# A change to a kernel

A Trainium2 kernel in Tile. Each change is traced through the code before it is run; then its result is given, and at the end why.

## The inputs

From the reference program:

~~~python
D_MODEL = 1024
BATCH = 1
SEQ = 512
DEPTH = 2
GRID_W = 64
CTX_LEN = 256
HEAD_DIM = 64
GROUP_W = D_MODEL // 4
N_HEADS = GROUP_W // HEAD_DIM
N_KV_HEADS = N_HEADS // 2
GQ = N_HEADS // N_KV_HEADS
KV_W = N_KV_HEADS * HEAD_DIM
IN_W = 5 * GROUP_W + 2 * (GROUP_W + 2 * KV_W)
SHORT_CONV = 3
CONF_CONV = 31
WINDOW = 128
Q_BLOCK = 128
N_EXPERTS = 16
EXPERT_FF = D_MODEL
CAPACITY_FACTOR = 2
ROPE_THETA = 10000.0
EPS = 1e-6
DEPTH_2 = 1
GDN_HEADS = 4
GDN_HEAD_DIM = 128
GDN_WIDTH = GDN_HEADS * GDN_HEAD_DIM
CONV_WIDTH = 4
CHUNK = 64
SWA_HEADS = 8
SWA_HEAD_DIM = 64
SWA_WIDTH = SWA_HEADS * SWA_HEAD_DIM
DILATED_CONFIGS = ((128, 1), (512, 4), (2048, 16))
BAND_BLOCK = 128
MIX_WIDTH = GDN_WIDTH + SWA_WIDTH
IN_SIZES = (3 * GDN_WIDTH, GDN_WIDTH, GDN_HEADS, GDN_HEADS, SWA_WIDTH, SWA_WIDTH, SWA_WIDTH)
IN_COLS = sum(IN_SIZES)
IN_SPLITS = tuple(int(c) for c in np.cumsum(IN_SIZES)[:-1])
D_FF = 2816
FFN_CONV_WIDTH = 3
RMS_EPS = 1e-6
L2_EPS = 1e-6
def setup_inputs(seed=0):
    out = dict(first_inputs(seed))
    for name, value in second_inputs(seed + 1).items():
        if name != "x":
            out[name + "_2"] = value
    return out
def setup_inputs(seed=0):
    import zlib
    import numpy as np
    out = dict(_drawn_inputs(seed))
    spreads = {}
    factors = {'ada_b': 2.932,
     'norm1_g': 6.313,
     'norm2_g': 6.537,
     'conv_b_b': 64.0,
     'conv_ln_g': 200.0,
     'conv_ln_b': 200.0,
     'sink': 8.0,
     'q_norm_g': 57.565,
     'k_norm_g': 179.969,
     'final_g': 4.461,
     'ln1_2': 3.564,
     'gdn_norm_2': 6.349,
     'ln2_2': 11.122,
     'ln_f_2': 21.485}
    for name, (base, spread) in spreads.items():
        noise = np.random.default_rng([zlib.crc32(name.encode()), seed]).standard_normal(out[name].shape)
        drawn = base * np.exp(spread * noise) if base else spread * noise
        out[name] = __import__('jax').numpy.asarray(drawn.astype(out[name].dtype))
    for name, factor in factors.items():
        out[name] = (out[name] * factor).astype(out[name].dtype)
    return out
~~~

## The kernel

This version passes the check below. Parts that the changes do not touch are left out, as marked.

~~~python
import math
from contextlib import ExitStack, nullcontext
import numpy as np
import concourse.bass as bass
import concourse.tile as tile
from concourse import mybir
F32 = mybir.dt.float32
F32R = mybir.dt.float32r
I32 = mybir.dt.int32
U32 = mybir.dt.uint32
AF = mybir.ActivationFunctionType
OP = mybir.AluOpType
# ... lines 13 to 18 left out
def _tables():
# ... lines 20 to 41 left out
    inv = (f(10000.0) ** (-np.arange(16, dtype=f) / f(16))).astype(f)
    ar = row[:, None] * inv
    ac = col[:, None] * inv
# ... lines 45 to 82 left out
def run_all(*gens):
    live = [[0.0, i, g, 1.0 / n] for i, (g, n) in enumerate(gens)]
    while live:
        x = min(live)
        try:
            next(x[2])
            x[0] += x[3]
        except StopIteration:
            live.remove(x)
def dense_part(g, n):
    for _ in range(n):
        next(g)
        yield
def steps(g, n):
    for _ in range(n):
        if next(g, g) is g:
            return
        yield
# ... lines 101 to 103 left out
def main_kernel(ctx, tc, I, out, stop=None, dbg=None, manual=False):
    nc = tc.nc
    V, A, T, G, SY = nc.vector, nc.scalar, nc.tensor, nc.gpsimd, nc.sync
    if manual:
        ctx.enter_context(tc.manual_schedule())
    def pool(es, name, bufs=1, side="left", space=None):
        kw = {} if space is None else dict(space=space)
        if space is None:
            kw["side"] = side
        return es.enter_context(tc.tile_pool(name=name, bufs=bufs, reuse_waits="tile", **kw))
    cst = pool(ctx, "cst")
    wp = pool(ctx, "wp", 5)
    raws = {}
# ... lines 117 to 122 stand in the diff
    stA = cst.tile([128, 768], F32)
    stB = []
    tab = cst.tile([128, 148], F32)
    cols = cst.tile([128, 4, 128], F32)
    M = [cst.tile([128, 48, 2], F32, name=f"mod{l}") for l in range(2)]
    s2 = cst.tile([128, 8, 32], F32)
    sinkb = cst.tile([128, 8], F32)
    nsink = cst.tile([128, 8], F32)
    ones = cst.tile([128, 128], F32)
    eps = cst.tile([128, 1], F32)
    nsc = cst.tile([128, 1], F32)
# ... lines 134 to 141 stand in the diff
                         .rearrange("(k p) c -> p k c", p=128))
            raws["ada", l, b, hf] = r
    tabL = []
    def tb(n):
        o, w = OFF1[n]
# ... lines 147 to 151 left out
    entry = ExitStack()
    ent = pool(entry, "ent", side="right")
# ... lines 154 to 169 left out
    ada_load(0, 0, ada0[:, 0])
    A.dma_start(xin, I["x"][0].rearrange("(t p) d -> p t d", p=128))
    ada_load(0, 1, ada0[:, 1])
    A.dma_start(cin, I["ctx"][0].rearrange("(t p) d -> p t d", p=128))
    ada_load(0, 2, ada0[:, 2])
    ada_load(0, 3, ada0[:, 3])
# ... lines 176 to 197 left out
    def sq_add(pl, dst, src, n, first, scale=1.0):
        if first:
            A.activation(dst, src, AF.Square, scale=scale)
        else:
            t = pl.tile([128, 512], F32, name="sq")
# ... lines 203 to 215 left out
                         start=(i == 0), stop=(i == len(accs) - 1))
        return st[:, 0:2 * nt:2]
    def bcast_cols(ps, r, t0, n):
        for t in range(n):
            T.transpose(ps[:, t * 128:(t + 1) * 128], r[:, t0 + t:t0 + t + 1].to_broadcast([128, 128]), ident)
# ... lines 221 to 228 stand in the diff
                for i in range(2):
# ... lines 230 to 235 stand in the diff
            p = psp.tile([128, 512], F32, name="misc")
            for j in range(4):
                T.transpose(p[:, 128 * j:128 * j + 128], sb[:, 128 * j:128 * j + 128], ident)
            mm = M[l][:, 4 * b:4 * b + 4, :]
            V.tensor_reduce(mm, p.rearrange("p (j q s) -> p j s q", j=4, q=4)[:, :, 0:2, :], axis=AX.X, op=OP.add)
            V.tensor_tensor(mm, mm, cols[:, g, o + 48 * l + 4 * b:o + 48 * l + 4 * b + 4, None].to_broadcast([128, 4, 2]),
                            op=OP.add)
            yield
    if True:
        with ExitStack() as e0:
            ep = pool(e0, "entp", 2, space=bass.MemoryType.PSUM)
            sqp = pool(e0, "sqe", 4)
            class PE_:
                def tile(self, shape, dt, name, bufs=None):
                    return ep.tile(shape, dt, name="tp", bufs=4)
# ... lines 251 to 258 left out
            ga = ada_gen(0, (0, 1, 2, 3), sqp, pse)
# ... lines 260 to 276 left out
            drain(ga)
        entry.close()
        def norm1(l, srcs, hh, hl, sqp, psp):
# ... lines 280 to 283 left out
            for s, (x, n) in enumerate(srcs):
                o = 512 * s
                with (tc.high_priority(offset=150) if l == 1 and s == 0 else nullcontext()):
# ... lines 287 to 289 left out
                    for k in range(8):
                        t1 = sqp.tile([128, 512], F32, name="sq")
                        V.scalar_tensor_tensor(t1[:, :n], x[:, k, :], a1[:, k, s:s + 1], rb[:, :n], op0=OP.mult, op1=OP.mult)
                        A.activation(hh[:, k, o:o + n], t1[:, :n], AF.Identity, bias=M[l][:, k, s:s + 1])
                        V.scalar_tensor_tensor(hl[:, k, o:o + n], t1[:, :n], M[l][:, k, s:s + 1],
                                               hh[:, k, o:o + n].bitcast(F32), op0=OP.add, op1=OP.subtract)
        def dense(units, hh, hl, dw, dps, la=3):
# ... lines 297 to 301 left out
            def split(i):
                if i < len(units):
                    nk = units[i][4] if len(units[i]) > 3 else 8
                    hi[i] = []
                    for a in range(0, nk, 4):
                        n = min(4, nk - a)
                        wh = dw.tile([128, 4, 128], F32R, name="wh")
                        wl = dw.tile([128, 4, 128], F32R, name="wl")
                        A.activation(wh[:, :n], raw[i][:, a:a + n], AF.Copy)
                        G.tensor_tensor(wl[:, :n], raw[i][:, a:a + n], wh[:, :n].bitcast(F32), op=OP.subtract)
                        hi[i].append((wh, wl))
# ... lines 313 to 316 left out
            for i, u in enumerate(units):
# ... lines 318 to 321 left out
                ws = hi.pop(i)
# ... lines 323 to 328 left out
                for k in range(nk):
                    wh, wl = ws[k // 4]
                    for w, h in ((wh, hh), (wh, hl), (wl, hh)):
# ... lines 332 to 336 left out
                    if k == 3:
                        yield
                yield
# ... lines 340 to 342 left out
                yield
        def colload(src, c0, n=128):
            def f(raw):
                SY.dma_start(raw[:, :, 0:n], src[:, c0:c0 + n].rearrange("(k p) c -> p k c", p=128))
            return f
        def colload2(src, ca, cb):
            def f(raw):
                for h, c in enumerate((ca, cb)):
# ... lines 351 to 357 stand in the diff
            for i, (s, n, mask) in enumerate(segs):
                if mask is not None:
                    ms = P[:, o:o + n]
                    V.tensor_tensor_reduce(out=ms, in0=s[:, :n], in1=mask, op0=OP.add, op1=OP.max,
                                           scale=1.0, scalar=NEG, accum_out=sm[:, i:i + 1])
                    ins.append(ms)
                else:
                    V.tensor_reduce(sm[:, i:i + 1], s[:, :n], axis=AX.X, op=OP.max)
                    ins.append(s[:, :n])
# ... lines 367 to 374 left out
            for i, (s, n, _) in enumerate(segs):
                A.activation(P[:, o:o + n], ins[i], AF.Exp, bias=nb, scale=scale, accum_out=sm[:, 4 + i:5 + i])
# ... lines 377 to 388 left out
            V.tensor_scalar(P[:, :o], P[:, :o], sm[:, 8:9], None, op0=OP.mult)
            return P, o
        def attend(ap, aps, groups, pw=768):
            items = []
            for gr in groups:
                st = {}
                for bi, n in enumerate(gr[1]):
                    items.append((gr, st, bi, n))
            Ps, PTs = {}, {}
            def scores(i, g):
                hd, n = items[i][0][0][g], items[i][3]
                segs = []
                for kT, w, mask in hd["segs"](n):
                    s = aps.tile([128, 512], F32, name="s")
                    T.matmul(s[:, :w], lhsT=hd["q"](n), rhs=kT, start=True, stop=True)
                    segs.append((s, w, mask))
                Ps[i, g] = softmax_rows(ap, segs, pw, hd["scale"](n), hd["nscale"](n), hd["sink"], hd["nsink"])
            def turn(i, g):
                P, w = Ps.pop((i, g))
                nt = w // 128
                PT = []
                for a in range(0, nt, 4):
                    e = min(nt, a + 4)
                    pt = aps.tile([128, 512], F32, name="pt")
                    for t in range(a, e):
                        T.transpose(pt[:, (t - a) * 128:(t - a + 1) * 128], P[:, t * 128:(t + 1) * 128], ident)
                    pb = ap.tile([128, 512], F32, name="PT", bufs=4)
# ... lines 416 to 419 left out
                    PT.append(pb)
# ... lines 421 to 435 left out
            for i in range(len(items) + 1):
                for g in range(2):
                    if i < len(items):
                        scores(i, g)
                        yield
                    if i > 0:
                        turn(i - 1, g)
                        yield
                if i > 0:
                    values(i - 1)
                    yield
        class Psum:
            def __init__(self, pl, bufs, alias={}):
                self.pl, self.bufs, self.alias = pl, bufs, alias
            def tile(self, shape, dt, name, bufs=None):
                name = self.alias.get(name, name)
                return self.pl.tile(shape, dt, name=name, bufs=self.bufs[name])
        def layer(l):
            has = l == 0
            NT = 768 if has else 512
            w_in = I["w_in"][l]
            srcs_kv = [(xT, 512), (xcT, 256)]
            with ExitStack() as es, ExitStack() as er:
                hlp = pool(es, "hlp")
                dw = pool(es, "dw", 3)
                sqp = pool(es, "sqp", 5)
                dp = pool(er, "dp", side="right")
                ap = pool(er, "ap", 2, side="right")
                ps = pool(es, "ps", space=bass.MemoryType.PSUM)
                psp = Psum(ps, {"px": 3, "s": 2, "pt": 1, "misc": 1, "y": 1}, {"pc": "px"})
                hh = hlp.tile([128, 8, 768], F32R)
                hl = hlp.tile([128, 8, 768], F32R)
                norm1(l, srcs_kv, hh, hl, sqp, psp)
                tabl = dp.tile([128, TAB1.shape[1] - 148], F32)
                G.dma_start(tabl, I["tab1"][:, 148:])
                tabL.append(tabl)
# ... lines 472 to 480 left out
                def rope(q, dst):
                    qs = sqp.tile([128, 512], F32, name="sq")
# ... lines 483 to 486 left out
                def ev_rope(dst):
                    def f(px, pc):
                        q = sqp.tile([128, 512], F32, name="sq")
# ... lines 490 to 494 left out
                def head_stats(px, pc, name):
                    nt = 6 if pc is not None else 4
                    sq = [sqp.tile([128, 512], F32, name="sq")]
                    A.activation(sq[0], px, AF.Square)
                    if pc is not None:
                        sq.append(sqp.tile([128, 512], F32, name="sq"))
                        A.activation(sq[1][:, :256], pc, AF.Square)
                    st = psp.tile([128, 512], F32, name="misc")
                    for t in range(nt):
                        T.matmul(st[:, 2 * t:2 * t + 2], lhsT=sq[t // 4][:, (t % 4) * 128:(t % 4 + 1) * 128], rhs=tb("hsel"),
# ... lines 505 to 508 left out
                def ev_dk(px, pc):
# ... lines 510 to 513 left out
                    for i, (p_, t0, n) in enumerate(((px, 0, 4), (pc, 4, 2))):
                        w = n * 128
                        k0 = sqp.tile([128, 512], F32, name="sq")
                        A.activation(k0[:, :w], p_, AF.Copy, scale=kn)
                        rx = sqp.tile([128, 512], F32, name="sq")
# ... lines 519 to 528 left out
                def ev_dq(j):
                    def f(px, pc):
# ... lines 531 to 536 left out
                        q = sqp.tile([128, 512], F32, name="sq")
# ... lines 538 to 542 left out
                def ev_v(dst):
                    def f(px, pc):
                        for p_, t0, n in ((px, 0, 4), (pc, 4, 2)):
                            vt = sqp.tile([128, 512], F32, name="sq")
# ... lines 547 to 555 left out
                ub = dp.tile([128, 2, PW + (PWC if has else 0)], F32)
# ... lines 557 to 569 left out
                def conv31():
                    acc = yT[:, 2:4, :]
                    cb = col("cb")
                    for j in range(2):
                        for o, n, b in ((0, 512, 0), (512, 256, PW))[:2 if has else 1]:
                            for t in range(31):
# ... lines 576 to 583 left out
                                if t % 4 == 3:
                                    yield
                            yield
                    for o, n in ((0, 512), (512, 256))[:2 if has else 1]:
# ... lines 588 to 593 left out
                        yield
                        sq = []
                        for j in range(2):
                            t = sqp.tile([128, 512], F32, name="sq")
                            A.activation(t[:, :n], acc[:, j, o:o + n], AF.Square)
                            sq.append(t)
                        st = psp.tile([128, 512], F32, name="misc")
                        nt = n // 128
                        for t in range(nt):
                            for j in range(2):
                                T.matmul(st[:, 2 * t:2 * t + 2], lhsT=sq[j][:, t * 128:(t + 1) * 128], rhs=ones[:, 0:2],
# ... lines 605 to 609 left out
                        yield
# ... lines 611 to 617 left out
                        yield
                acs = sgm
                uo = {0: 1, 1: 1 + 512 + 2}
                def mk_ua():
                    uab["t"] = dp.tile([128, 2, 514 + (258 if has else 0)], F32, name="ub")
# ... lines 623 to 630 left out
                def ev_ah(j):
                    def f(px, pc):
# ... lines 633 to 639 left out
                        for o, n, b in ((0, 512, 0), (512, 256, 514))[:2 if has else 1]:
# ... lines 641 to 661 left out
                u_kv = [unit("c_k", ev_rope(kTc), 768), unit("d_k", ev_dk, 768),
                        unit("c_v", ev_v(vC), 768), unit("d_v", ev_v(vD), 768)]
                u_q = [qunit("c_q", ev_rope(qC[:, j]), j) for j in range(2)] + \
                      [qunit("d_q", ev_dq(j), j) for j in range(2)]
                u_b = [unit("b_g", ev_bg(j), j=j) for j in range(2)] + [unit("b_v", ev_bv(j), j=j) for j in range(2)]
                u_a = [unit("a_c", ev_ac(j), j=j) for j in range(2)] + [unit("a_h", ev_ah(j), j=j) for j in range(2)] + \
# ... lines 668 to 670 left out
                def att_gen():
                    groups = []
                    for kv in range(2):
                        pr = slice(64 * kv, 64 * kv + 64)
                        hs = []
                        for g in range(2):
                            h = kv * 2 + g
                            def segs(n, pr=pr):
                                if n >= 4:
                                    return [(kTc[pr, 512:768], 256, None)]
                                a, b = max(0, n - 1), min(3, n + 1)
                                m0 = (a - n + 1) * 128
                                w = (b - a + 1) * 128
                                return [(kTc[pr, a * 128:(b + 1) * 128], w, tb("wmask")[:, m0:m0 + w]),
                                        (kTc[pr, 512:768], 256, None)]
                            def vs(n, pr=pr):
                                a, b = max(0, n - 1), min(3, n + 1)
                                ts = [4, 5] if n >= 4 else list(range(a, b + 1)) + [4, 5]
                                return [vC[:, t, pr] for t in ts]
                            hs.append(dict(q=q_of(qC, kv, g), segs=segs, v=vs, scale=lambda n: 0.125,
                                           nscale=lambda n: nsc[:, 0:1],
                                           sink=sinkb[:, 4 * l + h:4 * l + h + 1], nsink=nsink[:, 4 * l + h:4 * l + h + 1]))
                        groups.append((hs, tuple(range(4)), yT[:, 4 + kv, 0:512], 512))
                        if has:
                            groups.append((hs, (4, 5), yT[:, 4 + kv, 512:768], 256))
                        hs = []
                        for g in range(2):
                            def segs(n, pr=pr):
                                if n >= 4:
                                    return [(kTd[pr, 512:768], 256, None)]
                                return [(kTd[pr, 0:512], 512, None), (kTd[pr, 512:768], 256, None)]
                            def vs(n, pr=pr):
                                return [vD[:, t, pr] for t in ([4, 5] if n >= 4 else range(6))]
                            hs.append(dict(q=q_of(qD, kv, g), segs=segs, v=vs,
                                           scale=lambda n, kv=kv, g=g: rq[:, g, n, kv:kv + 1],
                                           nscale=lambda n, kv=kv, g=g: nrq[:, g, n, kv:kv + 1], sink=None, nsink=None))
                        groups.append((hs, tuple(range(4)), yT[:, 6 + kv, 0:512], 512))
                        if has:
                            groups.append((hs, (4, 5), yT[:, 6 + kv, 512:768], 256))
                    yield from attend(ap, psp, groups)
                def rest():
                    yield
                ga = iter(())
                if has:
                    def ada_rest():
# ... lines 716 to 730 stand in the diff
                        V.scalar_tensor_tensor(xT[:, m, :], px, M[l][:, 16 + m, 0:1], xT[:, m, :], op0=OP.mult, op1=OP.add)
                        sq_add(sqp, stA[:, 0:512], xT[:, m, :], 512, m == 0)
                        if pc is not None:
                            V.scalar_tensor_tensor(xcT[:, m, :], pc, M[l][:, 16 + m, 1:2], xcT[:, m, :],
                                                   op0=OP.mult, op1=OP.add)
                            sq_add(sqp, stA[:, 512:768], xcT[:, m, :], 256, m == 0)
                    return f
                drain(dense([(colload(I["w_out"][l], 128 * m), ev_o(m), NT) for m in range(8)], hh, hl, dw, psp))
                return rwp
        def experts(l, rwpA, nA, nB):
            has = l == 0
            NT = 768 if has else 512
            NTT = NT // 128
            srcs = [(xT, 512), (xcT, 256)][:2 if has else 1]
            seq = []
            for e in range(17):
                if e < 16:
                    seq.append(("g", e))
                if e > 0:
                    seq.append(("d", e - 1))
                if e < 16:
                    seq.append(("u", e))
# ... lines 753 to 758 left out
            def wload(n):
                for _ in range(n):
# ... lines 761 to 767 left out
                    elif k == "A":
                        r = rwpA.tile([128, 1024], F32, name="rawA", bufs=nA)
                    else:
                        r = rwpB[0].tile([128, 1024], F32, name="rawB", bufs=nB)
# ... lines 772 to 775 left out
            with ExitStack() as es:
# ... lines 777 to 785 left out
                with ExitStack() as e2:
# ... lines 787 to 799 left out
                    for s, (x, n) in enumerate(srcs):
# ... lines 801 to 803 left out
                        for k in range(8):
                            t1 = sqp.tile([128, 512], F32, name="sq")
# ... lines 806 to 828 left out
                    if has:
                        V.tensor_tensor(cmb[:, 0:2, 32:48], af[:, 4:6], sm[:, 4:6, None].to_broadcast([128, 2, 16]), op=OP.mult)
                    NP = 48 if has else 16
# ... lines 832 to 836 left out
                    for t in range(NTT):
                        ht = sqp.tile([128, 1024], F32, name="ht", bufs=2)
                        for hf in range(2):
                            p = psp.tile([128, 512], F32, name="misc")
                            for k in range(4):
                                T.transpose(p[:, k * 128:(k + 1) * 128], h2[:, hf * 4 + k, t * 128:(t + 1) * 128], ident)
                            A.activation(ht[:, hf * 512:(hf + 1) * 512], p, AF.Copy)
# ... lines 844 to 854 left out
                    if has:
                        V.memset(tg, 0.0)
                        V.memset(ti, 0.0)
                    for dst, src in ((tg, vals), (ti, idx)):
                        V.tensor_copy(dst[0:16].rearrange("p (r c) -> p r c", r=2), src[0:16, None, :].to_broadcast([16, 2, 64]))
                        if has:
# ... lines 861 to 867 left out
                    if has:
# ... lines 869 to 873 left out
                for hf in range(2):
                    V.tensor_copy(tA[0:64, hf, :], tok[0:64, hf:16:2])
                    V.tensor_copy(tA[64:128, hf, :], tok[64:128, 1 - hf:16:2])
                if has:
# ... lines 878 to 882 left out
                NX = 96 if has else 64
# ... lines 884 to 896 left out
                def xpose(e):
                    if e >= 16:
                        return
                    x = xg.pop(e)
                    xt = sp.tile([128, 8, NX], F32, name="xt")
                    for hf in range(2):
                        p = ps.tile([128, 512], F32, name="tr", bufs=2)
                        for k in range(4):
                            T.transpose(p[:, k * NX:(k + 1) * NX], x[:, (hf * 4 + k) * 128:(hf * 4 + k + 1) * 128],
                                        ident[:NX, :NX])
                        A.activation(xt[:, hf * 4:hf * 4 + 4, :].rearrange("p k c -> p (k c)"), p[:, :4 * NX], AF.Copy)
                    xsT[e] = xt
                def prod(px, pc, e, u, w, lx, lc, first, last):
                    for g in range(2):
                        hf = g ^ (e % 2)
                        T.matmul(px[64 * g:64 * g + 64, :], lhsT=lx(u), rhs=w[:, 512 * hf:512 * hf + 512],
                                 start=first, stop=last)
                    if has:
# ... lines 915 to 920 left out
                Y = {}
                def run_gu(w, e, mid):
                    px = ps.tile([128, 512], F32, name=("ax" if w == "g" else "ux"))
                    pc = ps.tile([128, 256], F32, name=("ac" if w == "g" else "uc")) if has else None
                    xt = xsT[e]
                    for u in range(8):
                        r = wt.pop((w, e, u))
# ... lines 928 to 933 left out
                def act(e):
                    ax, ac = acc.pop(("g", e))
                    sa = sp.tile([128, NX * 8], F32, name="sa")
                    A.activation(sa[:, 0:512], ax, AF.Silu)
                    if has:
                        A.activation(sa[:, 512:768], ac, AF.Silu)
                    acc["s", e] = sa
                def mul(e):
                    ux, uc = acc.pop(("u", e))
                    sa = acc["s", e]
                    V.tensor_tensor(sa[:, 0:512], ux, sa[:, 0:512], op=OP.mult)
                    if has:
                        V.tensor_tensor(sa[:, 512:768], uc, sa[:, 512:768], op=OP.mult)
                def hpose(e):
                    sa = acc.pop(("s", e))
                    h = sp.tile([128, NX // 16, 128], F32, name="hT")
                    p = ps.tile([128, 512], F32, name="tr", bufs=2)
# ... lines 951 to 953 left out
                    if has:
                        p = ps.tile([128, 512], F32, name="tr", bufs=2)
# ... lines 956 to 959 left out
                def down(e):
                    px = ps.tile([128, 512], F32, name="yx")
                    pc = ps.tile([128, 256], F32, name="yc") if has else None
                    h = hT.pop(e)
                    def lx(kt):
                        hf, j = divmod(kt, 4)
                        g = hf ^ (e % 2)
# ... lines 967 to 971 left out
                    for u in range(8):
                        r = wt.pop(("d", e, u))
                        prod(px, pc, e, u, r, lx, lc, u == 0, u == 7)
                        wload(1)
                    if e % 4 == 0:
                        Y["x", 0] = sp.tile([128, 2, 2, 512], F32R, name="Yx", bufs=2)
                        Y["x", 1] = sp.tile([128, 2, 2, 512], F32R, name="Yx", bufs=2)
                        if has:
                            Y["c"] = sp.tile([128, 2, 4, 256], F32R, name="Yc", bufs=1)
                    y = Y["x", (e % 4) // 2]
                    for g in range(2):
                        hf = g ^ (e % 2)
                        pr = slice(64 * g, 64 * g + 64)
                        gc = gcol[pr, e:e + 1]
                        A.activation(y[pr, 0, hf, :], px[pr, :], AF.Copy, scale=gc)
                        V.scalar_tensor_tensor(y[pr, 1, hf, :], px[pr, :], gc, y[pr, 0, hf, :].bitcast(F32),
                                               op0=OP.mult, op1=OP.subtract)
                    if has:
                        y = Y["c"]
                        for g in range(4):
                            q = (g - e) % 4
                            pr = slice(32 * g, 32 * g + 32)
# ... lines 994 to 997 left out
                def onehots(qd, pr):
                    ohs = []
                    for hf in range(2):
                        oh = sp.tile([128, 512], F32R, name="oh", bufs=4)
                        V.tensor_scalar(oh, iota, tA[:, hf, 2 * qd + pr:2 * qd + pr + 1], None, op0=OP.is_equal)
                        ohs.append(oh)
                    return ohs
                def scatter_x(qd, prs, last=False):
                    ohs = {pr: onehots(qd, pr) for pr in prs}
                    for m in range(8):
                        hf, c = divmod(m, 4)
                        p = ps.tile([128, 512], F32, name="tr", bufs=2)
                        n = 0
                        for pr in prs:
                            for hl_ in range(2):
                                T.matmul(p, lhsT=Y["x", pr][:, hl_, hf, c * 128:(c + 1) * 128], rhs=ohs[pr][hf],
# ... lines 1014 to 1016 left out
                        if last:
                            sq_add(sp, stA[:, 0:512], xT[:, m, :], 512, m == 0)
                            if not has:
                                sq_add(sp, stB[0], xT[:, m, :], 512, m == 0, scale=col("fg")[:, m:m + 1])
                def scatter_c(qd, last=False):
                    for q in range(4):
                        oh = sp.tile([128, 256], F32R, name="ohc", bufs=2)
                        V.tensor_scalar(oh, iota[:, :256], tC[:, q, qd:qd + 1], None, op0=OP.is_equal)
                        for c in range(2):
                            m = 2 * q + c
                            p = ps.tile([128, 512], F32, name="tr", bufs=2)
                            for hl_ in range(2):
                                T.matmul(p[:, :256], lhsT=Y["c"][:, hl_, q, c * 128:(c + 1) * 128], rhs=oh,
# ... lines 1030 to 1034 left out
                def scatter(qd):
                    scatter_x(qd, (0, 1))
                    if has:
# ... lines 1038 to 1041 left out
                for e in range(17):
# ... lines 1043 to 1049 left out
                    if e < 16:
                        mid = [lambda: xpose(e + 1)]
                        if e > 0 and e % 4 == 0:
                            mid.append(lambda: scatter(e // 4 - 1))
                        run_gu("u", e, mid)
                        mul(e)
                        gather(e + 2)
                    if e == 14:
                        scatter_x(3, (0,))
                scatter_x(3, (1,), last=True)
# ... lines 1060 to 1066 stand in the diff
                e1 = es.enter_context(ExitStack())
                sqp = pool(e1, "sqp3", W2)
                ps = pool(es, "ps2", 1, space=bass.MemoryType.PSUM)
                psp = Psum(ps, {"px": 2, "s": 1, "pt": 1, "g": 2, "misc": 1, "y": 1})
                psg = Psum(ps, {"g": 2}, {"misc": "g"})
                hh = f2.tile([128, 8, 512], F32R)
                hl = f2.tile([128, 8, 512], F32R)
                r1 = roots(sqp, tok_sums(psp, [stA], 4), 4, 1.0 / 1024)
                q1 = sqp.tile([128, 8], F32, name="q1", bufs=2)
# ... lines 1076 to 1081 stand in the diff
                bcast_cols(rb2, r2, 0, 4)
                def to_parts(t1, k):
                    A.activation(hh[:, k, :], t1, AF.Copy)
                    V.tensor_tensor(hl[:, k, :], t1, hh[:, k, :].bitcast(F32), op=OP.subtract)
                for k in range(8):
                    V.scalar_tensor_tensor(xT[:, k, :], xT[:, k, :], col("fg")[:, k:k + 1], rb1, op0=OP.mult, op1=OP.mult)
                    t1 = sqp.tile([128, 512], F32, name="sq")
# ... lines 1089 to 1091 left out
                with e1:
# ... lines 1093 to 1111 left out
                    for k in range(8):
                        for w, h in ((wbh, hh), (wbh, hl), (wbl, hh)):
                            T.matmul(pb[0:8, :], lhsT=w[:, k, :], rhs=h[:, k, :], start=(n == 0), stop=(n == 23))
                            n += 1
                    baT = sqp.tile([8, 512], F32, name="sq")
# ... lines 1117 to 1158 left out
                    def conv4(px, j):
                        t = sqp.tile([128, 512], F32, name="sq")
# ... lines 1161 to 1165 left out
                    def ev_qk(j):
                        def f(px, pc):
# ... lines 1168 to 1170 left out
                            sq = sqp.tile([128, 512], F32, name="sq")
                            V.tensor_tensor(sq, dst, dst, op=OP.mult)
                            st = psp.tile([128, 512], F32, name="misc")
                            for t_ in range(4):
                                T.matmul(st[:, 2 * t_:2 * t_ + 2], lhsT=sq[:, t_ * 128:(t_ + 1) * 128], rhs=ones[:, 0:2],
# ... lines 1176 to 1195 left out
                        return (colload(w_in, c0), ev, 512)
                    drain(dense([u(512 + 128 * j, ev_qk(4 + j)) for j in range(4)] +
                                [u(128 * j, ev_qk(j)) for j in range(4)] +
                                [u(1024 + 128 * j, ev_vv(8 + j)) for j in range(4)], hh, hl, dw, psp))
                    def hb(m):
# ... lines 1201 to 1215 stand in the diff
                            A.activation(d, d, AF.Exp)
                            D.append(d)
                        pk = psg.tile([128, 512], F32, name="misc")
                        pq = psg.tile([128, 512], F32, name="misc")
                        for h in range(4):
                            T.matmul(pk[:, h * 128:(h + 1) * 128], lhsT=qk[:, 4 + h, cs], rhs=qk[:, 4 + h, cs], start=True, stop=True)
                            T.matmul(pq[:, h * 128:(h + 1) * 128], lhsT=qk[:, 4 + h, cs], rhs=qk[:, h, cs], start=True, stop=True)
                        AT = sqp.tile([128, 4, 128], F32, name="AT", bufs=2)
                        V.tensor_tensor(flat(AT), pk, flat(D[0]), op=OP.mult)
                        Aq = sqp.tile([128, 4, 128], F32, name="Aq", bufs=2)
# ... lines 1226 to 1245 stand in the diff
                                T.matmul(p[:, h * 128:(h + 1) * 128], lhsT=P1[:, h, :], rhs=Y[:, h, :], start=True, stop=True)
                            if lv < 6:
                                p2 = psg.tile([128, 512], F32, name="misc")
                                for h in range(4):
# ... lines 1250 to 1255 stand in the diff
                                T.matmul(p[:, h * 128:(h + 1) * 128], lhsT=qk[:, 4 + h, cs], rhs=S[:, h, :], start=True, stop=True)
                            for h in range(4):
                                V.scalar_tensor_tensor(Vb[:, c, h, :], p[:, h * 128:(h + 1) * 128], nbe[:, c, h:h + 1],
                                                       Vb[:, c, h, :], op0=OP.mult, op1=OP.add)
# ... lines 1260 to 1268 stand in the diff
                                T.matmul(p[:, h * 128:(h + 1) * 128], lhsT=qk[:, h, cs], rhs=S[:, h, :], start=True, stop=True)
                            for h in range(4):
                                A.activation(o[:, h, :], p[:, h * 128:(h + 1) * 128], AF.Copy, scale=eG[:, c, h:h + 1])
                        if c < 3:
# ... lines 1273 to 1279 stand in the diff
                            for h in range(4):
                                T.matmul(p[:, h * 128:(h + 1) * 128], lhsT=Kd[:, h, :], rhs=vn[:, h, :], start=True, stop=True)
                            Sn = sqp.tile([128, 4, 128], F32, name="S", bufs=2)
                            if S is None:
                                V.tensor_copy(flat(Sn), p)
                            else:
                                for h in range(4):
                                    V.scalar_tensor_tensor(Sn[:, h, :], S[:, h, :], eGL[:, c, h:h + 1],
                                                           p[:, h * 128:(h + 1) * 128], op0=OP.mult, op1=OP.add)
                        p = psg.tile([128, 512], F32, name="misc")
                        for h in range(4):
                            T.matmul(p[:, h * 128:(h + 1) * 128], lhsT=Aq[:, h, :], rhs=vn[:, h, :], start=True, stop=True)
                        if S is not None:
                            V.tensor_tensor(flat(o), flat(o), p, op=OP.add)
# ... lines 1294 to 1301 stand in the diff
                        r = roots(sqp, so[:, :4], 4, 1.0 / 128)
                        V.tensor_tensor(o, o, r[:, :4, None].to_broadcast([128, 4, 128]), op=OP.mult)
                        p = psg.tile([128, 512], F32, name="misc")
# ... lines 1305 to 1310 stand in the diff
                            A.activation(t, px, AF.Silu)
                            V.tensor_tensor(yT[:, h, :], yT[:, h, :], t, op=OP.mult)
                        return f
                    def ev_cp(dst):
                        def f(px, pc):
                            A.activation(dst, px, AF.Copy)
                        return f
                    def ev_vb(vb):
                        def f(px, pc):
                            vt = sqp.tile([128, 512], F32, name="sq")
                            A.activation(vt, px, AF.Copy)
                            p = psp.tile([128, 512], F32, name="misc")
                            for t in range(4):
                                T.transpose(p[:, t * 128:(t + 1) * 128], vt[:, t * 128:(t + 1) * 128], ident)
                            V.tensor_copy(vb, p.rearrange("p (t c) -> p t c", t=4))
                        return f
                    def att(j, qb, kb, vb):
# ... lines 1328 to 1334 stand in the diff
                                q=lambda n, pr=pr: qb[pr, n * 128:(n + 1) * 128],
                                segs=lambda n, pr=pr, th=th: [(kb[pr, 0:(n + 1) * 128], (n + 1) * 128, th[:, 384 - 128 * n:512])],
                                v=lambda n, pr=pr: [vb[:, t, pr] for t in range(n + 1)],
                                scale=lambda n: 0.125, nscale=lambda n: nsc[:, 0:1], sink=None, nsink=None))
                        yield from attend(ap, psp, [(hs, tuple(range(4)), yT[:, 4 + j, :], 512)], 512)
                    for j in range(4):
# ... lines 1341 to 1343 left out
                        drain(dense([u(2056 + 128 * j, ev_cp(qb)), u(2568 + 128 * j, ev_cp(kb)),
                                     u(3080 + 128 * j, ev_vb(vb))], hh, hl, dw, psp))
                        drain(att(j, qb, kb, vb))
                    drain(dense([u(1536 + 128 * h, ev_z(h)) for h in range(4)], hh, hl, dw, psp))
# ... lines 1348 to 1354 left out
                    drain(dense([(colload(I["w_out_2"][0], 128 * m), ev_o2(m), 512) for m in range(8)], hh, hl, dw, psp))
                if stop == "s":
                    return
                with ExitStack() as e1:
# ... lines 1359 to 1363 left out
                    for k in range(8):
                        t1 = sqp.tile([128, 512], F32, name="sq")
# ... lines 1366 to 1371 left out
                    def ev_g(j):
                        def f(px, pc):
                            t = sqp.tile([128, 512], F32, name="sq")
# ... lines 1375 to 1381 left out
                    def ev_u(j):
                        def f(px, pc):
                            t = sgs.pop(j)
# ... lines 1385 to 1389 left out
                    for j in range(22):
                        us.append((colload(I["w_gate_2"][0], 128 * j), ev_g(j), 512))
                        us.append((colload(I["w_up_2"][0], 128 * j), ev_u(j), 512))
                    drain(dense(us, hh, hl, dw, psp))
# ... lines 1394 to 1399 left out
                    for m in range(8):
                        us.append((dload(m, 0, 8), None, 512, 0, 8))
                        us.append((dload(m, 8, 8), None, 512, 8, 8))
                        us.append((dload(m, 16, 6), ev_o2(m), 512, 16, 6))
                    drain(dense(us, fh, fl, dw, psp))
                if stop == "f":
                    return
                with ExitStack() as e1:
# ... lines 1408 to 1412 left out
                    for t in range(4):
                        ot = op_.tile([128, 1024], F32, name="ot")
                        for hf in range(2):
                            p = psp.tile([128, 512], F32, name="misc")
                            for k in range(4):
                                T.transpose(p[:, k * 128:(k + 1) * 128], xT[:, hf * 4 + k, t * 128:(t + 1) * 128], ident)
                            A.activation(ot[:, hf * 512:(hf + 1) * 512], p, AF.Copy, scale=r[:, t:t + 1])
                        SY.dma_start(out[0, t * 128:(t + 1) * 128, :], ot)
        def dump():
            SY.dma_start(dbg["xT"], xT)
            if stop in ("l0", "e0"):
# ... lines 1424 to 1431 stand in the diff
                experts(l, rwp, *((18, 2), (20, 6))[l])
            if stop == f"e{l}":
                return dump()
        second()
        if stop:
            return dump()
_INS = ['x', 'c', 'ctx', 'c_ctx', 'ada_w', 'ada_b', 'norm1_g', 'norm2_g', 'w_in', 'conv_a_w', 'conv_b_w', 'conv_b_b',
# ... lines 1439 to 1441 left out
def kernel(**inputs):
# ... lines 1443 to 1445 left out
    arrays, I = {}, {}
# ... lines 1447 to 1450 left out
        I[name] = nc.dram_tensor(f"in_{name}_dram", a.shape, mybir.dt.from_np(a.dtype), kind="ExternalInput").ap()
    out = nc.dram_tensor("out_0_dram", (1, 512, 1024), F32, kind="ExternalOutput").ap()
    with tile.TileContext(nc) as tc, ExitStack() as ctx:
        main_kernel(ctx, tc, I, out)
    r = _run(nc, [arrays], core_ids=[0])
    return r.results[0]["out_0_dram"]
~~~

## The check

Each version is built for the chip and then run in the instruction-level simulator with its race detector on. The run must end, and the outputs must be finite and agree with the reference within bounds. A version can fail by a data race, a semaphore race, a deadlock, NaN or inf, wrong values, a read of memory that it has not written, or a refusal by the build. The simulator fills memory that was never written with NaN and refuses most reads of bytes that still belong to an earlier tile. Tile gives a tile its slot at its first write; tiles of one tag take their slots in the order in which the code first writes them, while other ready work may be reordered; a deadlock over slots is found when the kernel is built.

## Change 1, to the kernel above

~~~diff
--- before.py
+++ after.py
@@ -117,6 +117,8 @@
     RO = {}
     lc = ExitStack()
     ctx.enter_context(lc)
+    sb_es = ExitStack()
+    ctx.enter_context(sb_es)
     lctx = pool(lc, "lctx", side="right")
     xT = cst.tile([128, 8, 512], F32)
     xcT = lctx.tile([128, 8, 256], F32)
@@ -134,8 +136,10 @@
     def raw_tile():
         raw = wp.tile([128, 1024], F32, name="raw")
         return raw
-    def ada_load(l, b, tile_=None):
-        for hf in range(4):
+    def ada_load(l, b, tile_=None, hfs=range(4)):
+        for hf in hfs:
+            if ("ada", l, b, hf) in raws:
+                continue
             r = raw_tile() if tile_ is None else tile_[:, hf, :]
             SY.dma_start(r.rearrange("p (k c) -> p k c", k=2),
                          I["ada_w"][l, hf * 256:(hf + 1) * 256, b * 512:(b + 1) * 512]
@@ -221,8 +225,7 @@
     def ada_gen(l, blocks, pl, psp):
         g, o, n = RO["adab"]
         for b in blocks:
-            if ("ada", l, b, 0) not in raws:
-                ada_load(l, b)
+            ada_load(l, b)
             p = psp.tile([128, 512], F32, name="misc")
             for hf in range(4):
                 r = raws.pop(("ada", l, b, hf)).rearrange("p (k c) -> p k c", k=2)
@@ -230,6 +233,8 @@
                     q = (hf % 2) * 2 + i
                     T.matmul(p[32 * q:32 * q + 32, :], lhsT=s2[:, hf * 2 + i, :], rhs=r[:, i, :],
                              start=(hf < 2), stop=(hf >= 2))
+            if 3 < b < 11:
+                ada_load(l, b + 1, hfs=range(3))
             sb = pl.tile([128, 512], F32, name="sq")
             A.activation(sb, p, AF.Copy)
             yield
@@ -351,7 +356,7 @@
                     SY.dma_start(raw[:, :, 64 * h:64 * h + 64], src[:, c:c + 64].rearrange("(k p) c -> p k c", p=128))
             return f
         def softmax_rows(ap, segs, pw, scale, nscale, sink, nsk):
-            P = ap.tile([128, pw], F32, name="P", bufs=3)
+            P = ap.tile([128, pw], F32, name="P", bufs=3 if pw > 512 else 2)
             o = 0
             sm = ap.tile([128, 16], F32, name="sms", bufs=6)
             ins = []
@@ -716,15 +721,17 @@
                         yield from ada_gen(0, range(4, 12), sqp, psp)
                         yield from ada_gen(1, range(0, 12), sqp, psp)
                     ga = ada_rest()
-                gd = dense((u_kv + u_q if has else u_q + u_kv) + u_b + u_a, hh, hl, dw, psp)
-                run_all((dense_part(gd, 12 * 3), 36), (steps(ga, 24), 24))
-                run_all((gd, 18), (att_gen(), 120 if has else 80), (conv31(), 42 if has else 21), (ga, 20))
+                gd = dense(u_b + (u_kv + u_q if has else u_q + u_kv) + u_a, hh, hl, dw, psp)
+                run_all((dense_part(gd, 4 * 3), 12), (steps(ga, 8), 8))
+                run_all((dense_part(gd, 8 * 3), 24), (steps(ga, 16), 16), (conv31(), 42 if has else 21))
+                run_all((gd, 18), (att_gen(), 120 if has else 80), (ga, 20))
                 for k in (4, 5, 6, 7, 2, 3, 0, 1):
                     A.activation(hh[:, k, :NT], yT[:, k, :], AF.Copy)
                     V.tensor_tensor(hl[:, k, :NT], yT[:, k, :], hh[:, k, :NT].bitcast(F32), op=OP.subtract)
                 er.close()
                 if not has:
                     lc.close()
+                    stB.append(pool(sb_es, "stb", side="right").tile([128, 512], F32, name="stB"))
                 rwp = rwp_es.enter_context(tc.tile_pool(name=f"rwp{l}", bufs=1, reuse_waits="tile", side="right"))
                 def ev_o(m):
                     def f(px, pc):
@@ -1060,7 +1067,7 @@
                 if has:
                     scatter_c(3, last=True)
         def second():
-            W2 = 6
+            W2 = 3
             with ExitStack() as es:
                 f2 = pool(es, "f2", 1)
                 dw = pool(es, "dw2", 3)
@@ -1076,6 +1083,7 @@
                 V.tensor_tensor(q1[:, :4], r1[:, :4], r1[:, :4], op=OP.mult)
                 V.tensor_tensor(q1[:, :4], tok_sums(psp, stB, 4), q1[:, :4], op=OP.mult)
                 r2 = roots(sqp, q1[:, :4], 4, 1.0 / 1024)
+                sb_es.close()
                 rb1 = psp.tile([128, 512], F32, name="misc")
                 bcast_cols(rb1, r1, 0, 4)
                 rb2 = psp.tile([128, 512], F32, name="misc")
@@ -1201,15 +1209,17 @@
                         return t2(m)[:, None, :].to_broadcast([128, 4, 128])
                     def flat(x):
                         return x.rearrange("p h c -> p (h c)")
-                    S = None
-                    for c in range(4):
+                    inv = {}
+                    S_ = [None]
+                    NGQ = 4
+                    def prep(c):
                         cs = slice(c * 128, (c + 1) * 128)
                         D = []
                         for gcol_, m in ((Gp, "nstrict"), (Gc, "ncaus")):
                             pr = psg.tile([128, 512], F32, name="misc")
                             for h in range(4):
                                 T.transpose(pr[:, h * 128:(h + 1) * 128], gcol_[:, c, h:h + 1].to_broadcast([128, 128]), ident)
-                            d = sqp.tile([128, 4, 128], F32, name="sq")
+                            d = sqp.tile([128, 4, 128], F32, name="gq", bufs=NGQ)
                             for h in range(4):
                                 V.scalar_tensor_tensor(d[:, h, :], pr[:, h * 128:(h + 1) * 128], nG[:, c, h:h + 1], t2(m),
                                                        op0=OP.add, op1=OP.add)
@@ -1226,20 +1236,21 @@
                         V.tensor_tensor(flat(Aq), pq, flat(D[1]), op=OP.mult)
                         X = sqp.tile([128, 4, 128], F32, name="X", bufs=2)
                         Y = sqp.tile([128, 4, 128], F32, name="Y", bufs=2)
-                        Q = sqp.tile([128, 4, 128], F32, name="sq")
+                        Q = sqp.tile([128, 4, 128], F32, name="gq", bufs=NGQ)
                         G.tensor_tensor(Q, AT, hb("lev0"), op=OP.mult)
                         V.tensor_tensor(Y, ident[:, None, :].to_broadcast([128, 4, 128]), Q, op=OP.subtract)
                         p = psg.tile([128, 512], F32, name="misc")
                         for h in range(4):
                             T.transpose(p[:, h * 128:(h + 1) * 128], Y[:, h, :], ident)
                         A.activation(flat(X), p, AF.Copy)
+                        yield
                         for lv in range(1, 7):
-                            Q = sqp.tile([128, 4, 128], F32, name="sq")
+                            Q = sqp.tile([128, 4, 128], F32, name="gq", bufs=NGQ)
                             G.tensor_tensor(Q, AT, hb(f"lev{lv}"), op=OP.mult)
                             p = psg.tile([128, 512], F32, name="misc")
                             for h in range(4):
                                 T.matmul(p[:, h * 128:(h + 1) * 128], lhsT=Q[:, h, :], rhs=X[:, h, :], start=True, stop=True)
-                            P1 = sqp.tile([128, 4, 128], F32, name="sq")
+                            P1 = sqp.tile([128, 4, 128], F32, name="gq", bufs=NGQ)
                             A.activation(flat(P1), p, AF.Copy)
                             p = psg.tile([128, 512], F32, name="misc")
                             for h in range(4):
@@ -1250,6 +1261,12 @@
                                     T.matmul(p2[:, h * 128:(h + 1) * 128], lhsT=Y[:, h, :], rhs=P1[:, h, :], start=True, stop=True)
                                 V.tensor_tensor(flat(X), flat(X), p2, op=OP.subtract)
                             V.tensor_tensor(flat(Y), flat(Y), p, op=OP.subtract)
+                            yield
+                        inv[c] = (Aq, Y)
+                    def state(c):
+                        cs = slice(c * 128, (c + 1) * 128)
+                        Aq, Y = inv.pop(c)
+                        S = S_[0]
                         if S is not None:
                             p = psg.tile([128, 512], F32, name="misc")
                             for h in range(4):
@@ -1260,9 +1277,9 @@
                         p = psg.tile([128, 512], F32, name="misc")
                         for h in range(4):
                             T.matmul(p[:, h * 128:(h + 1) * 128], lhsT=Y[:, h, :], rhs=Vb[:, c, h, :], start=True, stop=True)
-                        vn = sqp.tile([128, 4, 128], F32, name="sq")
+                        vn = sqp.tile([128, 4, 128], F32, name="gs", bufs=3)
                         A.activation(flat(vn), p, AF.Copy)
-                        o = sqp.tile([128, 4, 128], F32, name="sq")
+                        o = sqp.tile([128, 4, 128], F32, name="gs", bufs=3)
                         if S is not None:
                             p = psg.tile([128, 512], F32, name="misc")
                             for h in range(4):
@@ -1273,7 +1290,7 @@
                             p = psg.tile([128, 512], F32, name="misc")
                             for h in range(4):
                                 T.transpose(p[:, h * 128:(h + 1) * 128], qk[:, 4 + h, cs], ident)
-                            Kd = sqp.tile([128, 4, 128], F32, name="sq")
+                            Kd = sqp.tile([128, 4, 128], F32, name="gs", bufs=3)
                             for h in range(4):
                                 A.activation(Kd[:, h, :], p[:, h * 128:(h + 1) * 128], AF.Copy, scale=ekd[:, c, h:h + 1])
                             p = psg.tile([128, 512], F32, name="misc")
@@ -1294,8 +1311,8 @@
                         else:
                             V.tensor_copy(flat(o), p)
                         if c < 3:
-                            S = Sn
-                        sq = sqp.tile([128, 4, 128], F32, name="sq")
+                            S_[0] = Sn
+                        sq = sqp.tile([128, 4, 128], F32, name="gs", bufs=3)
                         V.tensor_tensor(sq, o, o, op=OP.mult)
                         so = sqp.tile([128, 8], F32, name="so", bufs=4)
                         V.tensor_reduce(so[:, :4], sq, axis=AX.X, op=OP.add)
@@ -1305,6 +1322,11 @@
                         for h in range(4):
                             T.transpose(p[:, h * 128:(h + 1) * 128], o[:, h, :], ident)
                         A.activation(yT[:, 0:4, cs], p.rearrange("p (h c) -> p h c", h=4), AF.Copy, scale=col("gdn"))
+                    run_all((prep(0), 7), (prep(1), 7))
+                    state(0)
+                    run_all((prep(2), 7), (prep(3), 7))
+                    for c in range(1, 4):
+                        state(c)
                     def ev_z(h):
                         def f(px, pc):
                             t = sqp.tile([128, 512], F32, name="sq")
@@ -1328,7 +1350,7 @@
                         hs = []
                         for g_ in range(2):
                             h = 2 * j + g_
-                            th = sqp.tile([128, 512], F32, name="th", bufs=3)
+                            th = sqp.tile([128, 512], F32, name="th", bufs=2)
                             V.scalar_tensor_tensor(th, t2("dtab"), -(2.0 ** -(h + 1)), t2("ltab"), op0=OP.mult, op1=OP.add)
                             pr = slice(64 * g_, 64 * g_ + 64)
                             hs.append(dict(
@@ -1424,8 +1446,6 @@
                 SY.dma_start(dbg["xcT"], xcT)
         for l in range(2):
             with ExitStack() as rwp_es:
-                if l == 1:
-                    stB.append(pool(ctx, "stb").tile([128, 512], F32, name="stB"))
                 rwp = layer(l)
                 if stop == f"l{l}":
                     return dump()
~~~

### Trace

1. The diff, in order.
 - `sb_es`: a new ExitStack entered in `ctx` after `lc`.
 - `ada_load`: takes `hfs` and skips keys already in `raws`; tag `raw` of `wp`, 5 slots.
 - `ada_gen`: always calls `ada_load(l, b)`; for b = 4..10 it prefetches three quarters of block b+1.
 - `softmax_rows`: `P` has 2 slots when `pw` is 512.
 - `layer`: `u_b` units go first, and `conv31` runs beside the next 8 units instead of beside `u_a` and attention.
 - `stB`: moves to a right-side pool opened after `lc.close()` and closed in `second` after `q1`.
 - `W2`: 6 to 3, the slots of `sq` in `sqp3`.
 - Delta-rule loop: split into `prep(c)` and `state(c)`; new tags `gq` (4 slots) and `gs` (3 slots); driver `prep(0)|prep(1)`, `state(0)`, `prep(2)|prep(3)`, `state(1..3)`.
 - `th`: 3 slots to 2.

2. `stB`. Does a first use precede the append? The printed writer is `sq_add(sp, stB[0], ...)` under `not has` in `scatter_x`, called from `experts(1)`; the append is in `layer(1)`, earlier. The m == 0 trip is an `A.activation` that writes all 512 columns. The last readers are the `tok_sums(psp, stB, 4)` matmuls, before `sb_es.close()`. Right stack in layer 1: `lctx`, `dp`, `ap`; `er` and `lc` close, then `stb`, then the `rwp1` pool, which leaves with `rwp_es` before `second`. Last in, first out holds, and the printed pools open at that close take the left or PSUM.

3. Ada prefetch. Can three held tiles plus dense raws starve the fifth slot? Take b = 5 in layer 0: quarters 0, 1, 2 were loaded at b = 4. `ada_load(0, 5)` finds three keys and loads quarter 3 alone. If the dense stage holds two unsplit raws, quarter 3 is a sixth tile. Quarter 0's readers are two matmuls into `p` that need only quarter 0, `s2` and the `misc` slot, whose earlier users precede in the code. They do not depend on quarter 3, so quarter 0 is released and quarter 3 gets a slot. At b = 10 block 11 is prefetched; b = 11 prefetches nothing. No key is left over, since the same generator consumes them. The exact lookahead lines of `dense` are left out; nothing printed makes a cycle.

4. Unit order. Each unit gives three yields (k == 3, after the matmuls, after eviction). The old 12 * 3 covered kv, q and b units. Now 4 * 3 covers `u_b`, so `ub` is filled by `ev_bv` in code before `conv31` starts; 8 * 3 covers kv and q, before `att_gen`; 18 covers the six `u_a` units. `acs = sgm` and the second tile named `ub` in `mk_ua` belong to `u_a`, which now follows all of `conv31`. Reads of the first `ub` therefore precede the write of the second. `steps(ga, 8)` and `steps(ga, 16)` leave 16 of 40 ada steps for the last `run_all`.

5. `P` with 2 slots in `second`. At `scores(i,0)` the tiles of (i-1,0) and (i-1,1) are still held, so a third `P` is wanted. Does the release depend on it? `turn(i-1,0)` transposes `P` into `pt` and copies to `PT` (4 slots). It touches neither `s` nor the new `P`. It can run first; then (i,0) takes the slot. (i,1) likewise waits on `turn(i-1,1)`. It closes: slower, no cycle. `th` with 2 slots serves exactly the two heads of one j; the next j's two follow all readers.

6. `gq`. Per `prep` segment: D0, D1, then Q; D0 dies at `AT`, D1 at `Aq`, Q at `Y`. In a level: Q dies at its matmul, P1 at `p` and `p2`. None is held over a yield, so 4 slots serve two interleaved generators. `gs`: in `state`, `vn`, `o`, `Kd`, `sq`; `Kd` dies at the state-update matmul and `vn` at that and the `Aq` matmul, so `sq` finds a slot.

7. What does cross a yield or a call? `AT`, `X`, `Aq`, `Y`, all with `bufs=2`, unchanged context lines: `Aq = sqp.tile(..., name="Aq", bufs=2)`, `Y = sqp.tile(..., name="Y", bufs=2)`. `inv[c] = (Aq, Y)` keeps two of them until `state(c)`.
 - After `prep(0)|prep(1)`: Aq0, Aq1 fill both Aq slots; Y0, Y1 both Y slots.
 - `state(0)` reads Y0 as `lhsT` for the `Vb` product and Aq0 for the output product, and releases both.
 - `prep(2)`, first segment: Aq2 takes Aq0's slot, Y2 takes Y0's.
 - `prep(3)`, first segment: Aq3 needs a slot. Aq1's last reader is in `state(1)`, Aq2's in `state(2)`, both later in the code. Y3 stands the same way against Y1 and Y2.

8. Can `state(1)` be reordered ahead, as in steps 3 and 5? Its inputs Aq1, Y1, `S_[0]` from `state(0)`, `qk`, `Vb` do not need `prep(3)`. But every product there goes to `psg.tile(..., name="misc")`, which `psg` maps to tag `g` with 2 slots. The first line for S not None is such a `p`, and the `Y` product that reads Y1 is another. Tiles of one tag are first written in code order, so `state(1)`'s `g` tiles come after all of `prep(3)`'s, among them the `p` that receives `T.transpose(..., Y[:, h, :], ident)` of Y3 and the level products.

9. The chain closed. Y3's first write needs Y1's slot; Y1 is released only after `state(1)`'s `g` product; that `g` tile must follow `prep(3)`'s `g` tile for the transpose of Y3; that transpose needs Y3 written. Sooner still, `V.tensor_tensor(flat(Aq), pq, ...)` for c = 3 waits for Aq1's slot, and Aq1 waits for `state(1)`. PSUM `g` ordering removes the escape that closed steps 3 and 5. No schedule breaks it, because the old loop's one-c-at-a-time release is gone: three of each are live, with two slots.

10. Others. The new operands are the old ones under new tags: `G.tensor_tensor(Q, AT, hb(...))` stays in SBUF, as the Trainium skill's PSUM page requires of GpSimd. `S_[0]` is set in `state` for c < 3 and read by the next c. Space: `sqp3` grows by four 2 KiB tiles, less `th`, `P` and `stB`; the total cannot be formed from the printed lines.

11. Weighing. Prefetch, reordering, `stB` and `P` close on the printed lines. The slots of `Aq` and `Y` form a cycle with tag `g` on every schedule, expected to be found when the kernel is built, before any value is computed. The forecast is a deadlock over slots; the remaining doubt is a refusal for space.

Verdict before the run: it deadlocks (chance of passing: 4 in 100).

### Result

The version deadlocked.

~~~text
DeadlockException: Deadlock detected!
Tile Y_15232 (needed by I-15235, InstTensorTensor from kernel.py::1241) is waiting for a slot of tag 'Y' (without tag= or offset=, a tile's tag is its name) of pool 'sqp3' (bufs=2); all of that tag's slots are held by Y_14852, Y_15185.
Tile Aq_15229 (needed by I-15230, InstTensorTensor from kernel.py::1236) is waiting for a slot of tag 'Aq' (without tag= or offset=, a tile's tag is its name) of pool 'sqp3' (bufs=2); all of that tag's slots are held by Aq_14849, Aq_15182.
Tile raw_17000 (needed by I-17001, InstDMACopy from kernel.py::351) is waiting for a slot of tag 'raw' (without tag= or offset=, a tile's tag is its name) of pool 'wp' (bufs=5); all of that tag's slots are held by raw_16873, raw_16875, raw_16885, raw_16922, raw_16961.
Tile sq_16852 (needed by I-16853, InstActivation from kernel.py::1333) is waiting for a slot of tag 'sq' (without tag= or offset=, a tile's tag is its name) of pool 'sqp3' (bufs=3); all of that tag's slots are held by sq_16752, sq_16788, sq_16824.
Tile wh_16891 (needed by I-16893, InstActivation from kernel.py::315) is waiting for a slot of tag 'wh' (without tag= or offset=, a tile's tag is its name) of pool 'dw2' (bufs=3); all of that tag's slots are held by wh_16877, wh_16881, wh_16887.
If the tiles on a line above must be live at the same time, raise bufs= for their tag or give some of them another tag.
  line 1473, in kernel: with tile.TileContext(nc) as tc, ExitStack() as ctx:
~~~

## Trying a fix

Steps 7 to 9 hold: `Y_14852` and `Y_15185` are Y1 and Y2, `Aq_14849` and `Aq_15182` likewise; `Y_15232` and `Aq_15229` are chunk 3's. Calling `state(1)` before `prep(3)` frees a slot of each; `bufs=3` would too, but costs 4 KiB per partition.

~~~diff
--- before.py
+++ after.py
@@ -1325,6 +1325,7 @@
                     run_all((prep(0), 7), (prep(1), 7))
                     state(0)
+                    state(1)
                     run_all((prep(2), 7), (prep(3), 7))
-                    for c in range(1, 4):
+                    for c in range(2, 4):
                         state(c)
                     def ev_z(h):
~~~

After `state(0)` and `state(1)` all readers of both `Aq` and both `Y` tiles, and their `g` tiles, precede the second pair of preps. At most two of each tag are then live. `S` never needs more than two, and no space is added. The waits at 1333 and 351 look like followers, since `ev_z` needs `yT` from `state`. Left over is a fault in the change's other parts that the stall hid. Chance of passing: 87 in 100.

The patched version passed the check.

The run confirms that calling `state(1)` early ends the stall and that the lines on `raw`, `sq` and `wh` named no separate fault; the patched version was not run on a chip. The patch cures the fault. Both pairs of preps stay interleaved; given up is the placing of the second pair ahead of `state(1)` in the code, and so of its `g` tiles. The choice with `bufs=3` was not run.

## Why change 1 failed

A slot is freed only after its tile's last use; the message lists Y1, Y2, Aq1 and Aq2, whose readers are still to come, as holding theirs. That first writes of a tag keep code order is in the check's text. So a consumer whose work needs a new tile of some tag cannot pass a producer, written earlier, that has yet to write its own tiles of that tag. Before the change the code placed each chunk's readers of `Aq` and `Y` before the next chunk's tiles, so `bufs=2` was enough.

On a chip. The build stops while the instructions are being ordered, so no program exists and nothing reaches a chip.

The trace in hindsight. Steps 7 to 9 decided it and hold: two slots each, c = 1 and c = 2 in them, and tag `g` barring `state(1)` from going first.

Step 9's "three of each are live, with two slots" is to be read as two held and a third requested, as the message lists.

Step 7's list of what crosses a call leaves out `S`, which `S_[0]` carries from one `state` to the next; its two slots suffice, so the forecast is not touched. Step 3 rested on left-out lines of `dense`, and step 10 left the space total open. The patched version keeps the change's prefetch, `P`, `th`, `stB` and `W2` lines, so its pass settles those doubts for the check.

To carry over. When a loop is split into a producer and a consumer, count the tiles carried from one to the other against their `bufs` at each later producer call, and check whether a tag that both use, in PSUM or in SBUF, or a data dependence keeps the consumer from being moved ahead.
